# A change to a kernel

A Trainium2 kernel in Tile. Each change is traced through the code before it is run; then its result is given, and at the end why.

## The inputs

From the reference program:

~~~python
D_MODEL = 1024
BATCH = 1
SEQ = 512
DEPTH = 2
N_GROUPS = 4
HEADS = 4
HEAD_DIM = 64
D_GROUP = HEADS * HEAD_DIM
D_MIX = N_GROUPS * D_GROUP
D_FF = 2816
Q_BLOCK = 128
ROPE_THETA = 10000.0
MLA_Q_RANK = 256
MLA_KV_RANK = 128
MLA_D_NOPE = 64
MLA_D_ROPE = 32
MLA_D_V = 64
NSA_CMP_LEN = 32
NSA_CMP_STRIDE = 16
NSA_SEL_LEN = 64
NSA_N_SEL = 8
NSA_N_INIT = 1
NSA_N_LOCAL = 2
NSA_WINDOW = 512
DSA_TOPK = 256
DSA_IDX_HEADS = 8
DSA_IDX_DIM = 32
DN_ALPHA = (2.0 * DEPTH) ** 0.25
DN_BETA = (8.0 * DEPTH) ** -0.25
LN_EPS = 1e-5
RMS_EPS = 1e-6
NEG_INF = -1e30
FORCE_SCORE = 1e4
D_IN = sum(w for _, w in IN_SPLITS)
kernel_name = 'hybrid_mla_nsa_dsa_stickbreak_block'
_drawn_inputs = setup_inputs
def setup_inputs(seed: int = 0) -> dict:
    key = jax.random.key(seed)
    keys = jax.random.split(key, 32)
    counter = [0]
    def nrm(shape, scale):
        k = keys[counter[0]]
        counter[0] += 1
        return jax.random.normal(k, shape, jnp.float32) * scale
    def gain(shape):
        return 1.0 + nrm(shape, 0.02)
    L, D = DEPTH, D_MODEL
    return {
        'x': nrm((BATCH, SEQ, D), 1.0),
        'ln1_g': gain((L, D)),
        'ln1_b': nrm((L, D), 0.02),
        'ffn1_w1': nrm((L, D, D_FF), D ** -0.5),
        'ffn1_w3': nrm((L, D, D_FF), D ** -0.5),
        'ffn1_w2': nrm((L, D_FF, D), DN_BETA * D_FF ** -0.5),
        'w_in': nrm((L, D, D_IN), D ** -0.5),
        'mla_q_norm': gain((L, MLA_Q_RANK)),
        'mla_w_uq': nrm((L, MLA_Q_RANK, HEADS * (MLA_D_NOPE + MLA_D_ROPE)), MLA_Q_RANK ** -0.5),
        'mla_kv_norm': gain((L, MLA_KV_RANK)),
        'mla_w_ukv': nrm((L, MLA_KV_RANK, HEADS * (MLA_D_NOPE + MLA_D_V)), MLA_KV_RANK ** -0.5),
        'nsa_cmp_pos': nrm((L, NSA_CMP_LEN, HEAD_DIM), 0.1),
        'nsa_cmp_wk1': nrm((L, NSA_CMP_LEN * HEAD_DIM, HEAD_DIM), (NSA_CMP_LEN * HEAD_DIM) ** -0.5),
        'nsa_cmp_wk2': nrm((L, HEAD_DIM, HEAD_DIM), HEAD_DIM ** -0.5),
        'nsa_cmp_wv1': nrm((L, NSA_CMP_LEN * HEAD_DIM, HEAD_DIM), (NSA_CMP_LEN * HEAD_DIM) ** -0.5),
        'nsa_cmp_wv2': nrm((L, HEAD_DIM, HEAD_DIM), HEAD_DIM ** -0.5),
        'group_norm_g': gain((L, D_MIX)),
        'w_out': nrm((L, D_MIX, D), DN_BETA * D_MIX ** -0.5),
        'ln2_g': gain((L, D)),
        'ln2_b': nrm((L, D), 0.02),
        'ffn2_w1': nrm((L, D, D_FF), D ** -0.5),
        'ffn2_w3': nrm((L, D, D_FF), D ** -0.5),
        'ffn2_w2': nrm((L, D_FF, D), DN_BETA * D_FF ** -0.5),
        'ln3_g': gain((L, D)),
        'ln3_b': nrm((L, D), 0.02),
    }
def setup_inputs(seed=0):
    import zlib
    import numpy as np
    out = dict(_drawn_inputs(seed))
    spreads = {}
    factors = {'mla_q_norm': 8.0, 'mla_kv_norm': 5.807, 'group_norm_g': 4.24}
    for name, (base, spread) in spreads.items():
        noise = np.random.default_rng([zlib.crc32(name.encode()), seed]).standard_normal(out[name].shape)
        drawn = base * np.exp(spread * noise) if base else spread * noise
        out[name] = jnp.asarray(drawn.astype(out[name].dtype))
    for name, factor in factors.items():
        out[name] = (out[name] * factor).astype(out[name].dtype)
    return out
~~~

## The kernel

This version passes the check below. Parts that the changes do not touch are left out, as marked.

~~~python
import heapq
import itertools
import numpy as np
import concourse.bass as bass
import concourse.tile as tile
from concourse import mybir
from concourse._compat import with_exitstack
F32 = mybir.dt.float32
F32R = mybir.dt.float32r
BF16 = mybir.dt.bfloat16
AF = mybir.ActivationFunctionType
OP = mybir.AluOpType
AX = mybir.AxisListType.X
P = 128
D = 1024
S = 512
NB = S // P
KD = D // P
DEPTH = 2
DFF = 2816
NM = DFF // P
PARTS = (6, 6, 5, 5)
EARLY = (3, 3)
REST = (6, 5, 5)
ALPHA = float((2.0 * DEPTH) ** 0.25)
NEG = -1e30
GONE = -3e38
SWAP = [(i + 16) % 32 for i in range(32)]
WA = 468
WB = 416
NT = 13
(T_IQ0, T_IQ1, T_KX, T_SQ0, T_SQ1, T_SK0, T_SK1, T_NQ0, T_NQ1, T_CMP, T_KSW, T_DQ0, T_DQ1) = range(NT)
class View:
    __slots__ = ("buf", "chain", "arr")
    def __init__(self, buf, chain, arr):
        self.buf, self.chain, self.arr = buf, chain, arr
    @property
    def shape(self):
        return self.arr.shape
    def __getitem__(self, idx):
        return View(self.buf, self.chain + (("__getitem__", (idx,), {}),), self.arr[idx])
    def split(self, n):
        a = self.arr
        s = np.lib.stride_tricks.as_strided(a, (a.shape[0], n, a.shape[1] // n),
                                            (a.strides[0], a.strides[1] * (a.shape[1] // n), a.strides[1]))
        return View(self.buf, self.chain + (("rearrange", ("p (a b) -> p a b",), {"a": n}),), s)
    def bitcast(self, dt):
        return View(self.buf, self.chain + (("bitcast", (dt,), {}),), self.arr)
    def to_broadcast(self, shape):
        return View(self.buf, self.chain + (("to_broadcast", (shape,), {}),), np.broadcast_to(self.arr, shape))
    def via(self, fn, shape):
        return View(self.buf, self.chain + ((fn, (), {}),), np.broadcast_to(self.arr[:1, :1].reshape([1] * len(shape)), shape))
# ... lines 53 to 55 left out
        if b.psum or any(callable(c[0]) for c in self.chain):
            return (0, P, 0, b.width // w, 0, w)
        a = self.arr
        at = a.__array_interface__["data"][0] - b.base
# ... lines 60 to 71 left out
    def ap(self):
        x = self.buf.real
        for name, args, kw in self.chain:
            x = name(x) if callable(name) else getattr(x, name)(*args, **kw)
        return x
class Buf:
    __slots__ = ("tag", "dtype", "width", "inner", "base", "psum", "real", "ops", "left", "order", "keep", "shape", "placed", "slot")
    def __init__(self, tag, shape, dtype):
        self.tag, self.dtype, self.psum = tag, dtype, tag.psum
        self.width = int(np.prod(shape[1:]))
        self.inner = int(np.prod(shape[2:])) if len(shape) > 2 else self.width
        one = np.zeros(1, np.int8)
# ... lines 84 to 92 left out
    def bind(self):
        t = self.tag
        t.count += 1
        flat = t.pool.tile([P, t.width if self.dtype == t.dtype else self.width], self.dtype,
                           tag=f"{t.name}{self.slot}", bufs=1, name=f"{t.name}{self.slot}_{t.count}")
        r = flat[:, :self.width]
        if len(self.shape) == 3:
            r = r.rearrange("p (a b) -> p a b", a=self.shape[1])
        elif len(self.shape) == 4:
            r = r.rearrange("p (a b c) -> p a b c", a=self.shape[1], b=self.shape[2])
        self.real = r
class Tag:
    def __init__(self, pool, name, bufs, width, dtype, psum, reserve):
        self.pool, self.name, self.bufs, self.width, self.dtype, self.psum = pool, name, bufs, width, dtype, psum
        self.free, self.made, self.next, self.waiting, self.count = bufs, [], 0, {}, 0
        self.slots = list(range(bufs))
        self.reserve = bufs if reserve is None else reserve
class Op:
    __slots__ = ("eng", "fn", "args", "kw", "cost", "costs", "level", "prio", "succ", "need", "ready", "bufs", "dma", "idx", "start", "work", "ln", "queued")
class Plan:
    HOP, STEP = 210, 60
    TICK, WARM = 3413, 3060
    def __init__(self, nc):
        self.nc = nc
        self.ops = []
        self.acc = {}
        self.shift = 0
        self.ln = False
        self.vector, self.scalar, self.gpsimd, self.tensor, self.sync = (
            Recorder(self, e) for e in ("vector", "scalar", "gpsimd", "tensor", "sync"))
    def either(self, *engines):
        return Recorder(self, "/".join(engines))
    def tag(self, pool, name, bufs, shape, dtype=None, psum=False, reserve=None):
        return Tag(pool, name, bufs, int(np.prod(shape)), dtype or F32, psum, reserve)
    def buf(self, tag, shape, dtype=None, at=None):
        dtype = dtype or F32
        b = Buf(tag, [P] + list(shape), dtype)
        arr = b.ops[0]
        b.ops = []
        return View(b, (), arr)
    def add(self, eng, fn, args, kw):
        o = Op()
        o.eng, o.fn, o.args, o.kw = eng, fn, args, kw
        o.idx, o.start = len(self.ops), None
        o.prio = o.idx + self.shift
        o.succ, o.need, o.ready, o.bufs = [], 0, 0, []
        writes = [args[0]] if args and isinstance(args[0], View) else []
        reads = [a for a in list(args[1:]) + list(kw.values()) if isinstance(a, View)]
        if kw.get("accum_out") is not None:
            reads = [r for r in reads if r is not kw["accum_out"]]
            writes.append(kw["accum_out"])
        o.costs = {e: cost(e, fn, args, kw) for e in eng.split("/")}
        o.cost, o.dma = o.costs[eng.split("/")[0]]
        o.ln, o.queued = self.ln, set()
        o.work = work(fn, args) if eng == "tensor" else 0
        preds = {}
        for v, w in [(r, False) for r in reads] + [(x, True) for x in writes]:
            b, reg = v.buf, v.region()
            log = self.acc.setdefault(id(b), {})
            for other in list(log):
                if not (other[0] < reg[1] and reg[0] < other[1] and other[2] < reg[3] and reg[2] < other[3]
                        and other[4] < reg[5] and reg[4] < other[5]):
                    continue
                writers, readers = log[other]
                for p in writers:
                    if p is not o:
                        preds[p.idx] = p
                if w or b.psum:
                    for p in readers:
                        if p is not o and (w or p.eng != eng or "/" in eng):
                            preds[p.idx] = p
                if w and (reg[0] <= other[0] and other[1] <= reg[1] and reg[2] <= other[2] and other[3] <= reg[3]
                          and reg[4] <= other[4] and other[5] <= reg[5]):
                    del log[other]
            log.setdefault(reg, ([], []))[0 if w else 1].append(o)
            if not b.ops:
                assert w, (fn, "reads a buffer that nothing wrote")
                b.order = len(b.tag.made)
                b.tag.made.append(b)
            if not b.ops or b.ops[-1] is not o:
                b.ops.append(o)
                o.bufs.append(b)
        for p in preds.values():
            p.succ.append(o)
        o.need = len(preds)
        self.ops.append(o)
        return o
    def gap(self, o, q):
        if q.eng == o.eng and o.dma is None:
            return 0 if o.eng == "tensor" else self.STEP
        return self.HOP
# ... lines 184 to 197 left out
        def push(o):
            if o.start is None:
                for e in o.costs:
                    if e not in o.queued:
                        o.queued.add(e)
                        heapq.heappush(heaps[e], (o.prio, o.idx, o))
        def eligible(o):
            for b in o.bufs:
                t = b.tag
                if b.placed:
                    continue
                if t.free <= (0 if t.made[t.next] is b else t.reserve):
                    t.waiting[o.idx] = o
                    return False
            return True
        def wake(t, now):
            while t.next < len(t.made) and t.made[t.next].placed:
                t.next += 1
            if t.free:
                for x in t.waiting.values():
                    push(x)
                t.waiting.clear()
# ... lines 220 to 290 left out
    def emit(self, tc):
        order = self.schedule()
        table = None
        with tc.manual_schedule():
            for o in order:
                if o.eng == "scalar" and o.fn == "activation":
                    old, table = table, next_table(table, o.args[2], o.ln)
                    if old != table and table != "silu":
                        self.nc.scalar.preload_act_table_set(table)
                for b in o.bufs:
                    if b.real is None:
                        b.bind()
                args = [a.ap() if isinstance(a, View) else a for a in o.args]
                kw = {k: a.ap() if isinstance(a, View) else a for k, a in o.kw.items()}
                if o.eng == "scalar" and o.fn == "tensor_copy":
                    self.nc.scalar.activation(*args, AF.Copy)
                elif o.fn == "relu":
                    if o.eng == "scalar":
                        self.nc.scalar.activation(*args, AF.Relu)
                    else:
                        self.nc.vector.tensor_scalar(*args, 0.0, None, op0=OP.max)
                elif o.fn == "scaled":
                    if o.eng == "scalar":
                        self.nc.scalar.activation(*args[:2], AF.Copy, scale=args[2])
                    else:
                        self.nc.vector.tensor_scalar(*args, None, op0=OP.mult)
                else:
                    getattr(getattr(self.nc, o.eng), o.fn)(*args, **kw)
def next_table(table, f, ln):
    if f == AF.Silu:
        return "silu"
    if f == AF.Tanh:
        return "exp_and_others"
    if f == AF.Ln or (f == AF.Exp and (ln or table in (None, "silu"))):
        return "natural_log_exp_and_others" if ln or f == AF.Ln else "exp_and_others"
    return table
class Recorder:
    def __init__(self, plan, eng):
        self.plan, self.eng = plan, eng
    def __getattr__(self, fn):
        return lambda *args, **kw: self.plan.add(self.eng, fn, args, kw)
def cost(eng, fn, args, kw):
    def n(v):
        return int(np.prod(v.shape[1:]))
# ... lines 335 to 350 left out
    psum = any(v.buf.psum for v in wide)
# ... lines 352 to 360 left out
    fast = fn in ("tensor_scalar", "tensor_copy", "memset", "relu", "scaled") and not psum
    column = any(isinstance(a, View) and n(a) == 1 for a in args[1:]) and w > 1
    return 68 + w * (0.52 if fast else 1.042) + 60 * column, None
def work(fn, args):
    if fn == "transpose":
        return 256 * args[1].shape[0] / P
    n = int(np.prod(args[2].shape[1:]))
    return n * args[1].shape[0] / P * (4 if args[2].buf.dtype == F32 else 1)
@with_exitstack
def block_kernel(ctx, tc, ins, out, dbg=None):
    nc = tc.nc
    pl = Plan(nc)
    V, A, G, PE, SP = pl.vector, pl.scalar, pl.gpsimd, pl.tensor, pl.sync
    AV, VG = pl.either("scalar", "vector"), pl.either("vector", "gpsimd")
    sb = ctx.enter_context(tc.tile_pool(name="sb", bufs=1))
    ps = ctx.enter_context(tc.tile_pool(name="ps", bufs=1, space=bass.MemoryType.PSUM))
    t_pm = pl.tag(ps, "pm", 2, [512], psum=True, reserve=0)
    t_ps = pl.tag(ps, "ps", 2, [512], psum=True, reserve=2)
    t_pt = pl.tag(ps, "pt", 2, [512], psum=True, reserve=0)
    t_po = pl.tag(ps, "po", 2, [512], psum=True, reserve=0)
    t_raw = pl.tag(sb, "raw", 3, [1024], reserve=3)
    t_hi = pl.tag(sb, "whi", 6, [1024], F32R, reserve=2)
    t_lo = pl.tag(sb, "wlo", 6, [1024], F32R, reserve=2)
    t_T = pl.tag(sb, "T", 18, [512], reserve=4)
    t_e = pl.tag(sb, "e", 7, [512], reserve=1)
    t_ln = pl.tag(sb, "ln", 2, [1024])
    t_y = pl.tag(sb, "y", 4, [256], reserve=1)
    t_yh = pl.tag(sb, "yh", 2, [256], F32R)
    t_yl = pl.tag(sb, "yl", 2, [256], F32R)
    t_s = pl.tag(sb, "s", 28, [16], reserve=7)
    singles = {}
    def single(name, shape, dt=F32):
        if name not in singles:
            n = int(np.prod(shape))
            singles[name] = pl.tag(sb, name, 1, [n], dt)
        return pl.buf(singles[name], shape, dt)
    def load(dst, src):
        SP.dma_start(dst, src)
    move = load
    def dump(name, ap):
        if dbg is not None and name in dbg:
            SP.dma_start(dbg[name], ap)
    def pm():
        return pl.buf(t_pm, [512])
    def psc():
        return pl.buf(t_ps, [512])
    def ptr():
        return pl.buf(t_pt, [512])
    def po():
        return pl.buf(t_po, [512])
    def ht(dt=F32):
        return pl.buf(t_T, [512], dt)
    def tmp():
        return pl.buf(t_e, [512])
    def small(n):
        return pl.buf(t_s, [n])
    def wunit(src, n=1024, cuts=1):
        raw, hi, lo = pl.buf(t_raw, [1024]), pl.buf(t_hi, [1024], F32R), pl.buf(t_lo, [1024], F32R)
        for i in range(cuts):
            c = slice(i * n // cuts, (i + 1) * n // cuts)
            rv = raw[:, c]
            load(rv.split(src.shape[1]) if len(src.shape) == 3 else rv, src if cuts == 1 else src[:, c])
            AV.tensor_copy(hi[:, c], raw[:, c])
            VG.tensor_tensor(lo[:, c], raw[:, c], hi[:, c].bitcast(F32), op=OP.subtract)
        return hi, lo
    def mm3(o, l, r, start, stop):
        PE.matmul(o, l[0], r[0], start=start, stop=False)
        PE.matmul(o, l[0], r[1], start=False, stop=False)
        PE.matmul(o, l[1], r[0], start=False, stop=stop)
    ident, identb = single("ident", [P]), single("identb", [P], BF16)
    maskd, masks, maskw = single("maskd", [P], BF16), single("masks", [P], BF16), single("maskw", [512], BF16)
    maskc = single("maskc", [NB, 32], BF16)
    ropet = single("ropet", [NB, 2, 32])
    epow, ones = single("epow", [4]), single("ones", [1])
    def constants():
        for b in range(NB):
            zr = pl.buf(t_ln, [D])
            load(zr, ins["x"][b * P:(b + 1) * P, :])
            G.tensor_scalar(z[:, b, :], zr, ALPHA, 0.0, op0=OP.mult, op1=OP.add)
        load(ident, ins["c_ident"])
        V.tensor_copy(identb, ident)
        mraw = pl.buf(t_raw, [1024])
        load(mraw, ins["c_mask"])
        V.tensor_copy(maskd, mraw[:, 384:512])
        V.tensor_copy(masks, mraw[:, 512:640])
        V.tensor_copy(maskw, mraw[:, 0:512])
        V.tensor_copy(maskc, mraw[:, 640:768].split(NB))
        load(ropet, ins["c_ropet"])
        V.memset(epow, -0.5)
        V.memset(ones, 1.0)
    xhi = single("xhi", [KD, 512], F32R)
    xlo = single("xlo", [KD, 512], F32R)
    z = single("z", [NB, D])
    def rsqrt(v, n, eps):
        t = small(n)
        V.tensor_scalar(t, v, eps, None, op0=OP.add)
        y = small(n)
        G.tensor_tensor(y, t, epow[:, :n], op=OP.pow)
        q = small(n)
        V.tensor_tensor(q, y, y, op=OP.mult)
        V.tensor_tensor(q, q, t, op=OP.mult)
        V.tensor_scalar(q, q, -0.5, 1.5, op0=OP.mult, op1=OP.add)
        r = small(n)
        V.tensor_tensor(r, y, q, op=OP.mult)
        return r
    def load_x():
        xr = single("rg", [4, 512])
        ln = None
        for k in range(KD):
            if k in (4, 6):
                ln = pl.buf(t_ln, [2, 512])
            r = xr[:, k, :] if k < 4 else ln[:, k % 2, :]
            load(r, ins["xT"][:, k, :])
            A.tensor_copy(xhi[:, k, :], r)
            V.tensor_tensor(xlo[:, k, :], r, xhi[:, k, :].bitcast(F32), op=OP.subtract)
    def ln_load(g, b):
        gb = single("rg", [2, D])
        load(gb[:, 0, :], g[None, :].to_broadcast([P, D]))
        load(gb[:, 1, :], b[None, :].to_broadcast([P, D]))
        return gb
    def to_xT(b, src, n):
        pt = ptr()
        for j in range(4):
            k = n * 4 + j
            PE.transpose(pt[:, j * P:(j + 1) * P], src[:, k * P:(k + 1) * P], ident)
        ks, ts = slice(n * 4, n * 4 + 4), slice(b * P, (b + 1) * P)
        pv = pt.split(4)
        AV.tensor_copy(xhi[:, ks, ts], pv)
        V.tensor_tensor(xlo[:, ks, ts], pv, xhi[:, ks, ts].bitcast(F32), op=OP.subtract)
    def ln_block(b, gb, last):
        st = pl.buf(t_s, [2, 6])
        for n in range(2):
            V.bn_stats(st[:, n, :], z[:, b, n * 512:(n + 1) * 512])
        mv = small(2)
        V.bn_aggr(mv, st)
        r = rsqrt(mv[:, 1:2], 1, 1e-5)
        y = pl.buf(t_ln, [D])
        for n in range(2):
            s = slice(n * 512, (n + 1) * 512)
            V.scalar_tensor_tensor(y[:, s], z[:, b, s], mv[:, 0:1], gb[:, 0, s], op0=OP.subtract, op1=OP.mult)
            V.scalar_tensor_tensor(y[:, s], y[:, s], r, gb[:, 1, s], op0=OP.mult, op1=OP.add)
            if last:
                SP.dma_start(out[b * P:(b + 1) * P, s], y[:, s])
            else:
                to_xT(b, y, n)
        if not last:
            G.tensor_scalar(z[:, b, :], y, ALPHA, 0.0, op0=OP.mult, op1=OP.add)
        return y
    def up(w, sl):
        p = pm()
        n = sl.stop - sl.start
        for k in range(KD):
            ks = slice(k * P, (k + 1) * P)
            mm3(p[:, :n], (w[0][:, ks], w[1][:, ks]), (xhi[:, k, sl], xlo[:, k, sl]), k == 0, k == KD - 1)
        return p
    def act(ps, h, sl):
        n = sl.stop - sl.start
        s = tmp()
        A.activation(s[:, :n], ps[0][:, :n], AF.Silu)
        V.tensor_tensor(s[:, :n], s[:, :n], ps[1][:, :n], op=OP.mult)
        AV.tensor_copy(h[0][:, sl], s[:, :n])
        VG.tensor_tensor(h[1][:, sl], s[:, :n], h[0][:, sl].bitcast(F32), op=OP.subtract)
    def down(b, n, hs, w2s, t0=0, scale=0.5):
        ts = slice(b * P - t0, (b + 1) * P - t0)
        ns = slice(n * 512, (n + 1) * 512)
        p = pm()
        for c in range(len(hs)):
            mm3(p, (hs[c][0][:, ts], hs[c][1][:, ts]), (w2s[c][0][:, ns], w2s[c][1][:, ns]), c == 0, c == len(hs) - 1)
        V.scalar_tensor_tensor(z[:, b, ns], p, scale, z[:, b, ns], op0=OP.mult, op1=OP.add)
    def ffn_half(w13, w2, half):
        m = 0
        for np_ in EARLY:
            hs = []
            for c in range(np_):
# ... lines 535 to 544 left out
                else:
                    A.activation(s[:, :n], p0[:, :n], AF.Tanh, scale=0.5)
                    V.scalar_tensor_tensor(s[:, :n], s[:, :n], 1.0, p0[:, :n], op0=OP.add, op1=OP.mult)
                V.tensor_tensor(s[:, :n], s[:, :n], p1[:, :n], op=OP.mult)
                AV.tensor_copy(hh[:, 0, :], s[:, :n])
                VG.tensor_tensor(hh[:, 1, :], s[:, :n], hh[:, 0, :].bitcast(F32), op=OP.subtract)
                hs.append((hh[:, 0, :], hh[:, 1, :]))
                yield
            w2s = [wunit(w2[(m + c) * P:(m + c + 1) * P, :]) for c in range(np_)]
            for b in (2 * half, 2 * half + 1):
                for n in range(2):
                    down(b, n, hs, w2s, half * 256, 0.5 if half else 0.25)
                    yield
            m += np_
    def ffn(w13, w2, g, bb, m, parts, halves, last):
        first = m == 0 and not halves
        for pi, np_ in enumerate(parts):
            hs = []
            c0 = 0
            if pi == 0 and halves:
                ws = [[wunit(w13[m + c, :, i]) for i in range(2)] for c in range(2)]
                hs = [(ht(F32R), ht(F32R)) for c in range(2)]
                for half in halves:
                    sl = slice(half * 256, half * 256 + 256)
                    for c in range(2):
                        act([up(w, sl) for w in ws[c]], hs[c], sl)
                c0 = 2
            for c in range(c0, np_):
                ws = [wunit(w13[m + c, :, 0], cuts=2 if m + c == 0 and first else 1)]
                if m + c == 0 and first:
                    load_x()
                ws.append(wunit(w13[m + c, :, 1]))
                h = (ht(F32R), ht(F32R))
                act([up(w, slice(0, 512)) for w in ws], h, slice(0, 512))
                hs.append(h)
                if m + c == 1 and first:
                    constants()
            if pi == len(parts) - 1:
                gb = ln_load(g, bb)
            w2s = [wunit(w2[(m + c) * P:(m + c + 1) * P, :]) for c in range(np_)]
            for b in range(NB):
                for n in range(2):
                    down(b, n, hs, w2s)
                if pi == len(parts) - 1:
                    ln_block(b, gb, last)
            m += np_
    def projT(w, rows=P):
        u = wunit(w)
        p = pm()
        for k in range(KD):
            ks = slice(k * P, (k + 1) * P)
            mm3(p, (u[0][:, ks], u[1][:, ks]), (xhi[:, k, :], xlo[:, k, :]), k == 0, k == KD - 1)
        return p
    def evac(p, t=None, scale=None):
        t = ht() if t is None else t
        if scale is None:
            AV.tensor_copy(t, p)
        else:
            AV.scaled(t, p, scale)
        return t
    def roped(zs, spans):
        sw, o = tmp(), ht()
        rope = rope_now[0]
        for r0, rn, tb in spans:
            rs = slice(r0, r0 + rn)
            V.stream_shuffle(sw[rs, :], zs[rs, :], SWAP)
            V.tensor_tensor(o[rs, :], zs[rs, :], rope[rs, tb, :], op=OP.mult)
            VG.tensor_tensor(sw[rs, :], sw[rs, :], rope[rs, tb + 1, :], op=OP.mult)
            VG.tensor_tensor(o[rs, :], o[rs, :], sw[rs, :], op=OP.add)
        return o
    TH, TI = 0, 2
    rope_now = [None]
    def proj_rope(w, spans, scale=None):
        return roped(evac(projT(w), tmp(), scale), spans)
    FULL_H = [(0, P, TH)]
    FULL_I = [(0, P, TI)]
    def transposed(pt_sb, src, n):
        p = ptr()
        for j in range(n // P):
            PE.transpose(p[:, j * P:(j + 1) * P], src[:, j * P:(j + 1) * P], ident)
        return p
# ... lines 626 to 648 left out
    def heads(t):
        return t.split(4)
    def bc(t):
        return t[:, :, None].to_broadcast([P, 4, 64])
    def ytile():
        return pl.buf(t_y, [256])
# ... lines 655 to 657 left out
        A.activation(scr, y, AF.Square, scale=1.0 / 16.0, accum_out=ss)
        r = rsqrt(ss, 1, 1e-6)
        pt = ptr()
# ... lines 661 to 675 left out
    def weave(main, *others):
        due = [0.0] * len(others)
        for _ in main:
            for i, (gen, rate) in enumerate(others):
                due[i] += rate
                while due[i] >= 1:
                    due[i] -= 1
                    next(gen, None)
    def drain(gen):
        for _ in gen:
            pass
    def mixer(l, filler):
        pl.ln = True
# ... lines 689 to 693 left out
        def wout(g):
            return [wunit(wo[(2 * g + c) * P:(2 * g + c + 1) * P, :]) for c in range(2)]
        def half(h):
            return slice((h % 2) * 64, (h % 2) * 64 + 64)
        def queries(x):
            out = []
            for i in range(2):
                own, other = half(i), half(i + 1)
                t = ht(F32R)
                AV.tensor_copy(t[own, :], x[own, :])
                VG.tensor_tensor(t[other, :], x[own, :], t[own, :].bitcast(F32), op=OP.subtract)
                out.append(t)
            return out
        def keys(x, i):
            own, other = half(i), half(i + 1)
            hi, lo = ht(F32R), ht(F32R)
            AV.tensor_copy(hi[own, :], x[own, :])
            AV.tensor_copy(hi[other, :], x[own, :])
            for r in (own, other):
                VG.tensor_tensor(lo[r, :], x[own, :], hi[own, :].bitcast(F32), op=OP.subtract)
            return hi, lo
        vt = single("vt", [NB, WA])
        us = [wunit(ins["wA"][l, j], 2 * WA) for j in range(4)]
        for b in range(NB):
            ts = slice(b * P, (b + 1) * P)
            p = pm()
            for k in range(KD):
                u, c0 = us[k // 2], (k % 2) * WA
                mm3(p[:, :WA], (xhi[:, k, ts], xlo[:, k, ts]), (u[0][:, c0:c0 + WA], u[1][:, c0:c0 + WA]),
                    k == 0, k == KD - 1)
            AV.tensor_copy(vt[:, b, :], p[:, :WA])
        V_SLC, V_WIN, V_DSA, V_SB, V_G, V_IW = 0, 64, 128, 192, 448, 460
        gates = single("gates", [NB, 12])
        A.activation(gates, vt[:, :, V_G:V_G + 12], AF.Exp, scale=-1.0)
        V.tensor_scalar(gates, gates, 1.0, None, op0=OP.add)
        V.reciprocal(gates, gates)
        iw = single("iw", [NB, 8])
        V.tensor_scalar(iw, vt[:, :, V_IW:V_IW + 8], 1.0 / 16.0, None, op0=OP.mult)
        bias = [None] + [single(f"acc{b}", [(b + 1) * P]) for b in range(1, NB)]
        dk = []
        ix, iqs = [], []
        def index_proj():
            kx = proj_rope(wT[T_KX], [(0, 64, TH), (64, 64, TI)])
            dk.extend(keys(kx, 0))
            k4, ik = tmp(), ht(F32R)
            ix.append(ik)
            move(k4[0:64, :], kx[64:128, :])
            move(k4[64:128, :], kx[64:128, :])
            AV.tensor_copy(ik, k4)
            for r in (slice(32, 64), slice(96, 128)):
                V.tensor_tensor(ik[r, :], k4[r, :], ik[r, :].bitcast(F32), op=OP.subtract)
            yield
            for c in range(2):
                qr = proj_rope(wT[T_IQ0 + c], FULL_I)
                yield
                for h in range(4):
                    q4, qs = tmp(), ht(F32R)
                    for i in range(4):
                        move(q4[i * 32:(i + 1) * 32, P:], qr[h * 32:(h + 1) * 32, P:])
                    AV.tensor_copy(qs[:, P:], q4[:, P:])
                    V.tensor_tensor(qs[64:128, P:], q4[64:128, P:], qs[64:128, P:].bitcast(F32), op=OP.subtract)
                    iqs.append(qs)
                yield
# ... lines 757 to 786 left out
        def sb_proj():
            for c in range(2):
                sq.append(evac(projT(wT[T_SQ0 + c]), scale=0.125))
                yield
                sk.append(evac(projT(wT[T_SK0 + c])))
                yield
# ... lines 793 to 824 left out
        M_SCALE = float(96.0 ** -0.5)
        mv = single("mv", [NB, 256])
        def mla_proj():
# ... lines 828 to 831 left out
            for b in range(NB):
# ... lines 833 to 846 left out
                AV.scaled(cn[:, 256:384], p[:, 256:384], r[:, 1:2])
                kr = p[:, 384:416].split(2)
                t2 = scr[:, 384:416].split(2)
                V.tensor_tensor(cn[:, 384:416], p[:, 384:416], ropet[:, b, 0, :], op=OP.mult)
                V.tensor_tensor(t2, kr[:, ::-1, :], ropet[:, b, 1, :].split(2), op=OP.mult)
                V.tensor_tensor(cn[:, 384:416], cn[:, 384:416], scr[:, 384:416], op=OP.add)
                pt = ptr()
                for c in range(3):
                    PE.transpose(pt[:, c * P:(c + 1) * P], cn[:, c * P:(c + 1) * P], ident)
                PE.transpose(pt[0:32, 384:512], cn[:, 384:416], ident)
                AV.scaled(cqT[0][:, ts], pt[:, 0:128], gc[:, 8:9])
                AV.scaled(cqT[1][:, ts], pt[:, 128:256], gc[:, 9:10])
                AV.scaled(ckT[:, ts], pt[:, 256:384], gc[:, 10:11])
                AV.tensor_copy(krT[0:32, ts], pt[0:32, 384:512])
                yield
            uq = pl.buf(t_raw, [1024])
            load(uq[:, :768].split(2), ins["uq"][l])
            uk = pl.buf(t_raw, [1024])
            load(uk[:, :512], ins["ukv"][l])
            mq.extend(ht() for h in range(4))
            mk.extend(ht() for h in range(4))
            for c in (2, 0, 1):
                p = pm()
                for k in range(2):
                    PE.matmul(p, uq[:, k * 384 + c * P:k * 384 + (c + 1) * P], cqT[k], start=(k == 0), stop=(k == 1))
                if c == 2:
                    qr = roped(evac(p, tmp(), M_SCALE), FULL_I)
                    for h in range(4):
                        move(mq[h][64:96, :], qr[h * 32:(h + 1) * 32, :])
# ... lines 876 to 908 left out
        def nsa_proj():
# ... lines 910 to 912 left out
            for c in range(2):
                x = proj_rope(wT[T_NQ0 + c], FULL_H, 0.125)
                nx.append(x)
                nq.extend(queries(x))
                yield
            ksw = proj_rope(wT[T_KSW], FULL_H)
            nk.extend((keys(ksw, 0), keys(ksw, 1)))
            yield
            cm = ht()
            pos = cm[:, 2 * P:2 * P + 32]
            load(pos, ins["cpos"][l])
            w2c, hg4 = cm[:, 0:P], cm[:, P:2 * P]
            load(w2c, ins["wkv2"][l])
            zw = pl.buf(t_ln, [1024])
            def residues(t, rs, r0):
                def fn(x):
                    a = x[rs, r0:]
                    return bass.AP(a.tensor, a.offset, [list(a.ap[0]), [1, 8], [16, 32]])
                return t.via(fn, (64, 8, 32))
            ph = []
            for i, (t, rs) in enumerate(((zr, slice(0, 64)), (zc, slice(64, 128)))):
                zi = zw[:, i * 272:(i + 1) * 272].split(8)
                AV.tensor_copy(zi[0:64, :, 0:32], residues(t, rs, 0))
                AV.tensor_copy(zi[64:128, :, 0:32], residues(t, rs, 8))
                V.tensor_copy(zi[:, :, 32:34], pos.split(2)[:, i, :].split(8))
                wc = pl.buf(t_raw, [1024])
                load(wc, ins["wkv1"][l, i])
                p = pm()
                for r in range(8):
                    PE.matmul(p[:, :34], wc[:, r * P:(r + 1) * P], zi[:, r, :], start=(r == 0), stop=(r == 7))
                ph.append(p)
            yield
            gel = cm[:, 320:512].split(6)
            kc = gel[:, 3:5, :]
            V.memset(gel, 0.0)
# ... lines 948 to 950 left out
            V.tensor_copy(sh[64:128], ph[1][0:64, 0:33])
            for rs, p, c in ((slice(0, 64), ph[0], 0), (slice(64, 128), ph[1], 1)):
                V.tensor_tensor(hx[rs], p[rs, c:c + 31], sh[rs, 0:31], op=OP.add)
                V.tensor_tensor(bc1[rs], p[rs, 32 + c:33 + c], sh[rs, 32:33], op=OP.add)
# ... lines 955 to 994 left out
        def nsa_attend(blocks):
            w_nsa = wout(1)
            kslc, kwin, ec = nk
            for b in blocks:
                n = (b + 1) * P
                ts = slice(b * P, (b + 1) * P)
                oc = po()
                PE.matmul(oc[:, :256], ec[:, ts], vc, start=True, stop=True)
                y = ytile()
                V.tensor_tensor(heads(y), heads(oc[:, :256]), bc(rc[:, b, :]), op=OP.mult)
                yield
                for g, (kk, v0) in enumerate(((kslc, V_SLC), (kwin, V_WIN))):
                    o = po()
                    rs = small(4)
                    yield from attend(b, lambda h: [(nq[h][:, ts], k[:, :n]) for k in kk],
                                      lambda h, j: vt[:, j, v0:v0 + 64], None, o, rs)
                    V.tensor_tensor(rs, rs, gates[:, b, 4 + 4 * g:8 + 4 * g], op=OP.mult)
                    t = ytile()
                    V.tensor_tensor(heads(t), heads(o[:, :256]), bc(rs), op=OP.mult)
                    VG.tensor_tensor(y, y, t, op=OP.add)
                dump(f"y_b{l}_{b}", y)
                group_out(b, y, gc[:, 2:4], w_nsa)
                yield
        dq = []
        def dsa_proj():
            for c in range(2):
                dq.extend(queries(proj_rope(wT[T_DQ0 + c], FULL_H, 0.125)))
                yield
        def dsa_attend(blocks, gb):
            w_dsa = wout(2)
            for b in blocks:
                n = (b + 1) * P
                ts = slice(b * P, (b + 1) * P)
                o = po()
                rs = small(4)
                yield from attend(b, lambda h: [(dq[h][:, ts], k[:, :n]) for k in dk],
                                  lambda h, j: vt[:, j, V_DSA:V_DSA + 64], None if b == 0 else bias[b][:, :n], o, rs)
                y = ytile()
                V.tensor_tensor(heads(y), heads(o[:, :256]), bc(rs), op=OP.mult)
                dump(f"y_c{l}_{b}", y)
                group_out(b, y, gc[:, 4:6], w_dsa)
                yield
                yy = ln_block(b, gb, False)
                dump(f"x2{l}_{b}", yy)
                yield
        def chain(*gens):
            for g in gens:
                yield from g
# ... lines 1043 to 1045 left out
        mp = mla_proj()
        weave(sb_attend(range(NB)), (isc, 1.5), (mp, 0.3), (chooser, 0))
        drain(isc)
        drain(mp)
        pl.ln = False
        npj, dpj = nsa_proj(), dsa_proj()
        weave(mla_attend((1, 0, 3, 2)), (npj, 0.3), (chooser, 1.3))
        drain(npj)
        weave(nsa_attend((0, 1)), (dpj, 0.15), (chooser, 0.8))
        drain(dpj)
        gb = ln_load(ins["ln2_g"][l], ins["ln2_b"][l])
        while bias[1].buf.dtype != BF16:
            next(chooser)
        weave(dsa_attend((1, 0), gb), (chooser, 0.5))
        weave(nsa_attend((3, 2)), (filler, 0.15), (chooser, 0.7))
        drain(chooser)
        weave(dsa_attend((3, 2), gb), (filler, 0.3))
        drain(filler)
    for l in range(DEPTH):
        ffn(ins["f1w13"][l], ins["f1w2"][l], ins["ln1_g"][l], ins["ln1_b"][l], 0, PARTS, (0, 1) if l else None, False)
        mixer(l, ffn_half(ins["f2w13"][l], ins["f2w2"][l], 0))
        weave(ffn_half(ins["f2w13"][l], ins["f2w2"][l], 1))
        ffn(ins["f2w13"][l], ins["f2w2"][l], ins["ln3_g"][l], ins["ln3_b"][l], sum(EARLY), REST, None, l == DEPTH - 1)
    pl.emit(tc)
    return pl
P64 = np.r_[0:16, 32:48, 16:32, 48:64]
def _head_cols(off, n):
    return np.concatenate([off + h * 64 + P64 for h in range(n)])
def _chunks():
    c = [np.arange(1452, 1580), np.arange(1580, 1708),
         np.r_[1324 + P64, 1708:1740, 1708:1740],
         np.arange(1748, 1876), np.arange(1876, 2004), np.arange(2004, 2132), np.arange(2132, 2260),
         _head_cols(416, 2), _head_cols(544, 2),
         np.r_[672 + P64, 736:800],
         np.r_[800 + P64, 928 + P64],
         _head_cols(1068, 2), _head_cols(1196, 2)]
    return np.concatenate(c)
COLS_A = np.r_[864:928, 992:1056, 1388:1452, 2260:2516, 1056:1068, 1740:1748]
COLS_B = np.r_[0:416]
def _rope(dim):
    inv = (10000.0 ** (-np.arange(0, dim, 2, dtype=np.float32) / np.float32(dim)).astype(np.float64)).astype(np.float32)
    ang = (np.arange(S, dtype=np.float32)[:, None] * inv[None, :]).astype(np.float64)
    return np.cos(ang).astype(np.float32), np.sin(ang).astype(np.float32)
def _constants():
# ... lines 1090 to 1093 left out
    hs = np.concatenate([-sh, sh], 1).T[P64]
    ic = np.concatenate([ci, ci], 1).T
    isn = np.concatenate([-si, si], 1).T
    rope = np.stack([np.tile(hc, (2, 1)), np.tile(hs, (2, 1)), np.tile(ic, (4, 1)), np.tile(isn, (4, 1))], 1)
# ... lines 1098 to 1110 left out
def layout(inputs):
    g = {k: np.asarray(v) for k, v in inputs.items()}
    L = DEPTH
# ... lines 1114 to 1137 left out
    def pairs(a):
        return a.reshape(L, 2, 2, 8, 64, -1).transpose(0, 2, 4, 3, 1, 5).reshape(L, P, 8, 2, -1)
# ... lines 1140 to 1142 left out
    w2 = np.concatenate([g["nsa_cmp_wk2"][:, :, P64], g["nsa_cmp_wv2"]], 1)
    o["wkv2"] = np.concatenate([w2, w2], 2)
    return {k: np.ascontiguousarray(v) for k, v in o.items()}
def kernel(**inputs):
# ... lines 1147 to 1150 left out
    arrays, ins = {}, {}
    for name, a in lay.items():
        arrays[f"in_{name}_dram"] = a
        ins[name] = nc.dram_tensor(f"in_{name}_dram", a.shape, mybir.dt.from_np(a.dtype), kind="ExternalInput").ap()
    out = nc.dram_tensor("out_0_dram", (S, D), F32, kind="ExternalOutput").ap()
# ... lines 1156 to 1160 left out
~~~

## The check

Each version is built for the chip and then run in the instruction-level simulator with its race detector on. The run must end, and the outputs must be finite and agree with the reference within bounds. A version can fail by a data race, a semaphore race, a deadlock, NaN or inf, wrong values, a read of memory that it has not written, or a refusal by the build. The simulator fills memory that was never written with NaN and refuses most reads of bytes that still belong to an earlier tile. Tile gives a tile its slot at its first write; tiles of one tag take their slots in the order in which the code first writes them, while other ready work may be reordered; a deadlock over slots is found when the kernel is built.

## Change 1, to the kernel above

~~~diff
--- before.py
+++ after.py
@@ -19,9 +19,10 @@
 DEPTH = 2
 DFF = 2816
 NM = DFF // P
-PARTS = (6, 6, 5, 5)
+PARTS = (6, 4, 4, 4, 4)
 EARLY = (3, 3)
-REST = (6, 5, 5)
+REST = (4, 4, 4, 4)
+WRES = 4
 ALPHA = float((2.0 * DEPTH) ** 0.25)
 NEG = -1e30
 GONE = -3e38
@@ -374,21 +375,18 @@
     AV, VG = pl.either("scalar", "vector"), pl.either("vector", "gpsimd")
     sb = ctx.enter_context(tc.tile_pool(name="sb", bufs=1))
     ps = ctx.enter_context(tc.tile_pool(name="ps", bufs=1, space=bass.MemoryType.PSUM))
-    t_pm = pl.tag(ps, "pm", 2, [512], psum=True, reserve=0)
+    t_pm = pl.tag(ps, "pm", 2, [512], psum=True, reserve=1)
     t_ps = pl.tag(ps, "ps", 2, [512], psum=True, reserve=2)
-    t_pt = pl.tag(ps, "pt", 2, [512], psum=True, reserve=0)
-    t_po = pl.tag(ps, "po", 2, [512], psum=True, reserve=0)
-    t_raw = pl.tag(sb, "raw", 3, [1024], reserve=3)
-    t_hi = pl.tag(sb, "whi", 6, [1024], F32R, reserve=2)
-    t_lo = pl.tag(sb, "wlo", 6, [1024], F32R, reserve=2)
+    t_pt = pl.tag(ps, "pt", 2, [512], psum=True, reserve=1)
+    t_po = pl.tag(ps, "po", 2, [512], psum=True, reserve=1)
+    t_W = pl.tag(sb, "W", 17, [1024], reserve=WRES)
     t_T = pl.tag(sb, "T", 18, [512], reserve=4)
     t_e = pl.tag(sb, "e", 7, [512], reserve=1)
-    t_ln = pl.tag(sb, "ln", 2, [1024])
     t_y = pl.tag(sb, "y", 4, [256], reserve=1)
     t_yh = pl.tag(sb, "yh", 2, [256], F32R)
     t_yl = pl.tag(sb, "yl", 2, [256], F32R)
     t_s = pl.tag(sb, "s", 28, [16], reserve=7)
-    singles = {}
+    singles = {n: pl.tag(sb, n, 1, [w]) for n, w in (("mv", 4 * 256), ("acc23", 7 * P))}
     def single(name, shape, dt=F32):
         if name not in singles:
             n = int(np.prod(shape))
@@ -415,14 +413,18 @@
     def small(n):
         return pl.buf(t_s, [n])
     def wunit(src, n=1024, cuts=1):
-        raw, hi, lo = pl.buf(t_raw, [1024]), pl.buf(t_hi, [1024], F32R), pl.buf(t_lo, [1024], F32R)
+        raw, hi, low = pl.buf(t_W, [1024]), pl.buf(t_W, [1024], F32R), pl.buf(t_W, [1024], F32R)
         for i in range(cuts):
             c = slice(i * n // cuts, (i + 1) * n // cuts)
             rv = raw[:, c]
             load(rv.split(src.shape[1]) if len(src.shape) == 3 else rv, src if cuts == 1 else src[:, c])
-            AV.tensor_copy(hi[:, c], raw[:, c])
-            VG.tensor_tensor(lo[:, c], raw[:, c], hi[:, c].bitcast(F32), op=OP.subtract)
-        return hi, lo
+            parts(hi[:, c], low[:, c], raw[:, c])
+        return hi, low
+    def f32(v):
+        return v.bitcast(F32)
+    def parts(hi, lo, x):
+        AV.tensor_copy(hi, f32(x))
+        VG.tensor_tensor(lo, f32(x), f32(hi), op=OP.subtract)
     def mm3(o, l, r, start, stop):
         PE.matmul(o, l[0], r[0], start=start, stop=False)
         PE.matmul(o, l[0], r[1], start=False, stop=False)
@@ -434,12 +436,12 @@
     epow, ones = single("epow", [4]), single("ones", [1])
     def constants():
         for b in range(NB):
-            zr = pl.buf(t_ln, [D])
+            zr = pl.buf(t_W, [D])
             load(zr, ins["x"][b * P:(b + 1) * P, :])
             G.tensor_scalar(z[:, b, :], zr, ALPHA, 0.0, op0=OP.mult, op1=OP.add)
         load(ident, ins["c_ident"])
         V.tensor_copy(identb, ident)
-        mraw = pl.buf(t_raw, [1024])
+        mraw = pl.buf(t_W, [1024])
         load(mraw, ins["c_mask"])
         V.tensor_copy(maskd, mraw[:, 384:512])
         V.tensor_copy(masks, mraw[:, 512:640])
@@ -468,15 +470,14 @@
         ln = None
         for k in range(KD):
             if k in (4, 6):
-                ln = pl.buf(t_ln, [2, 512])
+                ln = pl.buf(t_W, [2, 512])
             r = xr[:, k, :] if k < 4 else ln[:, k % 2, :]
             load(r, ins["xT"][:, k, :])
             A.tensor_copy(xhi[:, k, :], r)
             V.tensor_tensor(xlo[:, k, :], r, xhi[:, k, :].bitcast(F32), op=OP.subtract)
-    def ln_load(g, b):
-        gb = single("rg", [2, D])
-        load(gb[:, 0, :], g[None, :].to_broadcast([P, D]))
-        load(gb[:, 1, :], b[None, :].to_broadcast([P, D]))
+    def ln_load(g, b, gb):
+        load(gb[0], g[None, :].to_broadcast([P, D]))
+        load(gb[1], b[None, :].to_broadcast([P, D]))
         return gb
     def to_xT(b, src, n):
         pt = ptr()
@@ -494,11 +495,11 @@
         mv = small(2)
         V.bn_aggr(mv, st)
         r = rsqrt(mv[:, 1:2], 1, 1e-5)
-        y = pl.buf(t_ln, [D])
+        y = pl.buf(t_W, [D])
         for n in range(2):
             s = slice(n * 512, (n + 1) * 512)
-            V.scalar_tensor_tensor(y[:, s], z[:, b, s], mv[:, 0:1], gb[:, 0, s], op0=OP.subtract, op1=OP.mult)
-            V.scalar_tensor_tensor(y[:, s], y[:, s], r, gb[:, 1, s], op0=OP.mult, op1=OP.add)
+            V.scalar_tensor_tensor(y[:, s], z[:, b, s], mv[:, 0:1], gb[0][:, s], op0=OP.subtract, op1=OP.mult)
+            V.scalar_tensor_tensor(y[:, s], y[:, s], r, gb[1][:, s], op0=OP.mult, op1=OP.add)
             if last:
                 SP.dma_start(out[b * P:(b + 1) * P, s], y[:, s])
             else:
@@ -556,9 +557,75 @@
                     down(b, n, hs, w2s, half * 256, 0.5 if half else 0.25)
                     yield
             m += np_
-    def ffn(w13, w2, g, bb, m, parts, halves, last):
+    def token_sums():
+        q = lambda x, i, j: x[:, 4 * i:4 * i + 4, 256 * j:256 * j + 256]
+        b = {(i, j): (q(xhi, i, j), q(xlo, i, j)) for i in range(2) for j in range(2)}
+        raw = [pl.buf(t_W, [1024]).split(4) for i in range(4)]
+        rg, vt = single("rg", [2, 4, 256], F32R), single("vt", [2, 4, 256], F32R)
+        t1, t2, t3 = (rg[:, 0], rg[:, 1]), (vt[:, 0], vt[:, 1]), b[0, 1]
+        t4h, t4l = [ht(F32R).split(2) for i in range(2)], [ht(F32R).split(2) for i in range(2)]
+        def add(o, x, y, op=OP.add):
+            VG.tensor_tensor(o, f32(x), f32(y), op=op)
+        b12, b11, b22, b21 = raw
+        add(b12, *b[0, 1])
+        add(b11, *b[0, 0])
+        add(b22, *b[1, 1])
+        add(b21, *b[1, 0])
+        s1, s2, s3, s4 = b11, b22, b12, b21
+        add(s1, b12, b11, OP.subtract)
+        add(s3, b22, b12, OP.subtract)
+        add(s2, b22, s1, OP.subtract)
+        add(s4, b21, s2, OP.subtract)
+        for t, x in ((t2, s2), (t1, s1), (t3, s3)):
+            parts(t[0], t[1], x)
+        for i in range(2):
+            parts(t4h[i], t4l[i], s4[:, 2 * i:2 * i + 2])
+        cut = lambda t: [(t[0][:, k], t[1][:, k]) for k in range(4)]
+        t4 = [(t4h[k // 2][:, k % 2], t4l[k // 2][:, k % 2]) for k in range(4)]
+        return cut(b[0, 0]), cut(b[1, 0]), cut(b[1, 1]), cut(t1), cut(t2), cut(t3), t4
+    def up_pair(w13, m, xs, h):
+        b11, b21, b22, t1, t2, t3, t4 = xs
+        r1, r2, s12, s34 = (pl.buf(t_W, [1024]) for i in range(4))
+        h1, l1, h12, l12, h34, l34, hl = (pl.buf(t_W, [1024], F32R) for i in range(7))
+        load(r1, w13[m, :, 0])
+        load(r2, w13[m, :, 1])
+        lo, up_ = slice(0, 512), slice(512, 1024)
+        VG.tensor_tensor(s12[:, lo], r2[:, lo], r2[:, up_], op=OP.add)
+        VG.tensor_tensor(s12[:, up_], s12[:, lo], r1[:, lo], op=OP.subtract)
+        VG.tensor_tensor(s34[:, up_], r1[:, up_], s12[:, up_], op=OP.subtract)
+        VG.tensor_tensor(s34[:, lo], r1[:, lo], r2[:, lo], op=OP.subtract)
+        parts(h1, l1, r1)
+        parts(h12, l12, s12)
+        parts(h34, l34, s34)
+        parts(hl[:, lo], hl[:, up_], r2[:, up_])
+        A_, B, C, Q = psc().split(2), po().split(2), ptr(), pm()
+        u = single(("mv", "acc23")[m % 2], [3, 256])
+        tt = tmp()
+        t = tt.split(2)
+        def product(o, hi, low, xt):
+            for k in range(4):
+                ks = slice(k * P, (k + 1) * P)
+                mm3(o, (hi[:, ks], low[:, ks]), xt[k], k == 0, k == 3)
+        product(A_[:, 0], h1[:, lo], l1[:, lo], b11)
+        A.tensor_copy(t[:, 1], A_[:, 0])
+        product(B[:, 0], h1[:, up_], l1[:, up_], b21)
+        product(B[:, 1], h12[:, up_], l12[:, up_], t2)
+        V.tensor_tensor(u[:, 0:2], B, t[:, 1:2].to_broadcast([P, 2, 256]), op=OP.add)
+        A.activation(t[:, 0], u[:, 0], AF.Silu)
+        product(C[:, :256], h12[:, lo], l12[:, lo], t1)
+        product(A_[:, 1], h34[:, lo], l34[:, lo], t3)
+        V.tensor_tensor(u[:, 0], A_[:, 1], u[:, 1], op=OP.add)
+        V.tensor_tensor(u[:, 2:0:-1], u[:, 0:2], C[:, None, :256].to_broadcast([P, 2, 256]), op=OP.add)
+        product(Q[:, :256], hl[:, lo], hl[:, up_], t4)
+        product(Q[:, 256:], h34[:, up_], l34[:, up_], b22)
+        V.tensor_tensor(u[:, 0:2], u[:, 0:2], Q.split(2), op=OP.add)
+        A.activation(t[:, 1], u[:, 1], AF.Silu)
+        VG.tensor_tensor(t, t, u[:, 0:3:2], op=OP.mult)
+        parts(h[0], h[1], tt)
+    def ffn(w13, w2, g, bb, m, groups, halves, last):
         first = m == 0 and not halves
-        for pi, np_ in enumerate(parts):
+        xs = None if m == 0 else token_sums()
+        for pi, np_ in enumerate(groups):
             hs = []
             c0 = 0
             if pi == 0 and halves:
@@ -570,6 +637,13 @@
                         act([up(w, sl) for w in ws[c]], hs[c], sl)
                 c0 = 2
             for c in range(c0, np_):
+                if xs is None and (m + c > 1 or not first):
+                    xs = token_sums()
+                if xs is not None:
+                    h = (ht(F32R), ht(F32R))
+                    up_pair(w13, m + c, xs, h)
+                    hs.append(h)
+                    continue
                 ws = [wunit(w13[m + c, :, 0], cuts=2 if m + c == 0 and first else 1)]
                 if m + c == 0 and first:
                     load_x()
@@ -579,13 +653,13 @@
                 hs.append(h)
                 if m + c == 1 and first:
                     constants()
-            if pi == len(parts) - 1:
-                gb = ln_load(g, bb)
+            if pi == len(groups) - 1:
+                gb = ln_load(g, bb, [pl.buf(t_W, [D]) for i in range(2)])
             w2s = [wunit(w2[(m + c) * P:(m + c + 1) * P, :]) for c in range(np_)]
             for b in range(NB):
                 for n in range(2):
                     down(b, n, hs, w2s)
-                if pi == len(parts) - 1:
+                if pi == len(groups) - 1:
                     ln_block(b, gb, last)
             m += np_
     def projT(w, rows=P):
@@ -712,7 +786,7 @@
             for r in (own, other):
                 VG.tensor_tensor(lo[r, :], x[own, :], hi[own, :].bitcast(F32), op=OP.subtract)
             return hi, lo
-        vt = single("vt", [NB, WA])
+        vt = single("vt", [NB, 512])
         us = [wunit(ins["wA"][l, j], 2 * WA) for j in range(4)]
         for b in range(NB):
             ts = slice(b * P, (b + 1) * P)
@@ -721,7 +795,7 @@
                 u, c0 = us[k // 2], (k % 2) * WA
                 mm3(p[:, :WA], (xhi[:, k, ts], xlo[:, k, ts]), (u[0][:, c0:c0 + WA], u[1][:, c0:c0 + WA]),
                     k == 0, k == KD - 1)
-            AV.tensor_copy(vt[:, b, :], p[:, :WA])
+            AV.tensor_copy(vt[:, b, :WA], p[:, :WA])
         V_SLC, V_WIN, V_DSA, V_SB, V_G, V_IW = 0, 64, 128, 192, 448, 460
         gates = single("gates", [NB, 12])
         A.activation(gates, vt[:, :, V_G:V_G + 12], AF.Exp, scale=-1.0)
@@ -729,7 +803,8 @@
         V.reciprocal(gates, gates)
         iw = single("iw", [NB, 8])
         V.tensor_scalar(iw, vt[:, :, V_IW:V_IW + 8], 1.0 / 16.0, None, op0=OP.mult)
-        bias = [None] + [single(f"acc{b}", [(b + 1) * P]) for b in range(1, NB)]
+        a23 = single("acc23", [7 * P])
+        bias = [None, single("acc1", [2 * P]), a23[:, 0:3 * P], a23[:, 3 * P:7 * P]]
         dk = []
         ix, iqs = [], []
         def index_proj():
@@ -859,9 +934,9 @@
                 AV.scaled(ckT[:, ts], pt[:, 256:384], gc[:, 10:11])
                 AV.tensor_copy(krT[0:32, ts], pt[0:32, 384:512])
                 yield
-            uq = pl.buf(t_raw, [1024])
+            uq = pl.buf(t_W, [1024])
             load(uq[:, :768].split(2), ins["uq"][l])
-            uk = pl.buf(t_raw, [1024])
+            uk = pl.buf(t_W, [1024])
             load(uk[:, :512], ins["ukv"][l])
             mq.extend(ht() for h in range(4))
             mk.extend(ht() for h in range(4))
@@ -923,7 +998,7 @@
             load(pos, ins["cpos"][l])
             w2c, hg4 = cm[:, 0:P], cm[:, P:2 * P]
             load(w2c, ins["wkv2"][l])
-            zw = pl.buf(t_ln, [1024])
+            zw = pl.buf(t_W, [1024])
             def residues(t, rs, r0):
                 def fn(x):
                     a = x[rs, r0:]
@@ -935,7 +1010,7 @@
                 AV.tensor_copy(zi[0:64, :, 0:32], residues(t, rs, 0))
                 AV.tensor_copy(zi[64:128, :, 0:32], residues(t, rs, 8))
                 V.tensor_copy(zi[:, :, 32:34], pos.split(2)[:, i, :].split(8))
-                wc = pl.buf(t_raw, [1024])
+                wc = pl.buf(t_W, [1024])
                 load(wc, ins["wkv1"][l, i])
                 p = pm()
                 for r in range(8):
@@ -1053,7 +1128,8 @@
         drain(npj)
         weave(nsa_attend((0, 1)), (dpj, 0.15), (chooser, 0.8))
         drain(dpj)
-        gb = ln_load(ins["ln2_g"][l], ins["ln2_b"][l])
+        gb = single("rg", [2, D])
+        gb = ln_load(ins["ln2_g"][l], ins["ln2_b"][l], [gb[:, 0, :], gb[:, 1, :]])
         while bias[1].buf.dtype != BF16:
             next(chooser)
         weave(dsa_attend((1, 0), gb), (chooser, 0.5))
~~~

### Trace

Step 1. The hunks, in order.
- `PARTS` becomes (6,4,4,4,4), `REST` (4,4,4,4), and `WRES = 4` is new.
- PSUM tags `pm`, `pt`, `po` go from reserve 0 to 1. Tags `raw`(3), `whi`(6), `wlo`(6), `ln`(2) merge into `W`, 17 slots. `mv` and `acc23` are created early.
- `wunit` draws three `W` buffers; `f32` and `parts` are helpers. `constants`, `load_x` and `ln_block` use `W`; `ln_load` takes its destinations.
- `token_sums` and `up_pair` are new: seven products replace eight.
- `ffn` gets `groups`, `xs`, and gain/bias in `W`. `vt` becomes [4,512]; `acc2` and `acc3` become slices of `acc23`; `uq`, `uk`, `zw`, `wc` move to `W`; the mixer gain stays in `rg`.

Step 2. Chunk counts. 6+4+4+4+4 = 22 = `NM`. `EARLY` gives 6 and `REST` 16, again 22. Every `m` is visited once.

Step 3. Space. Old: 3+6+6+2 = 17 slots of 4096 B; `W` is 17 of 4096 B. `acc2`+`acc3` = 1536+2048 = 3584 B = 7·128·4, and `mv` stays 4096 B. Only `vt` grows, 7488 to 8192 B. `t_T`, `t_e`, `rg` are unchanged in size. Growth is 704 B. The printed buffers sum to about 204 KiB of about 208 KiB: xhi/xlo 32, z 16, W 68, T 36, e 14, y/yh/yl 8, s 1.75, rg 8, vt 8, mv 4, acc 4.5, constants and small ones near 4. Some singles are in lines left out, so the total cannot be formed exactly.

Step 4. Do names and dtypes agree? `rg` is first made by `load_x` as F32, 2048 wide; `token_sums` asks F32R [2,4,256], also 2048. `bind` uses `self.width` when dtypes differ, the same 8192 B. `vt` is first made F32R at 2048 and later asked F32 [4,512], 2048. `u` is 768 wide, inside 1024 (`mv`) and 896 (`acc23`). `parts` no longer clashes inside `ffn`, whose argument is now `groups`.

Step 5. Algebra. Let A11, A12 be the k halves of `r1`, A21, A22 those of `r2`, and Bij k half i, token half j. `s12` = (A21+A22, that minus A11) = (S1, S2). `s34` low = A11−A21 = S3, up = A12−S2 = S4. In `token_sums`, s1 = B12−B11 lands on b11; s3 = B22−B12 on b12, after s1 has read b12; s2 = B22−s1 on b22, after s3 has read b22; s4 = B21−s2. That last is the negative of the usual T4, so its product must be added. It is: `V.tensor_tensor(u[:, 0:2], u[:, 0:2], Q.split(2), op=OP.add)`.

Step 6. `up_pair` values. The B drain gives u0 = P2+P1 = C11 and u1 = P6+P1. `t[:,0]` = Silu(C11). Then u0 = P7+u1, and the reversed write gives u2 = u0+P5 = C22, u1 = u1+P5. The Q drain gives u0 = C21 and u1 = C12. `t[:,1]` = Silu(C12), and `u[:, 0:3:2]` supplies C21 and C22. Both halves match silu(gate)·up.

Step 7. Does `u[:, 2:0:-1]` overlap its input harmfully? The output goes u2 first, then u1; the input goes u0, then u1. u2 is not an input, and u1 is read at the element where it is written. The Trainium skill's VectorE page gives fp32 `tensor_tensor` only the one-element mode, so no second port runs ahead. `region` for a negative SBUF step is partly left out. Even if it misplaced the write, the same op reads `u[:, 0:2]`; it therefore follows the P7 write, and the Q drain's write to `u[:, 0:2]` follows it through that read. The last read of u2 follows the Q drain through u0.

Step 8. PSUM. B holds two groups in one bank, as do A_ and Q. The PSUM page of the Trainium skill says a second `first_mm` clears the whole bank's bits, which would break an open first group. Can the scheduler interleave them? `region` returns the full buffer for PSUM, so each matmul is an overlapping writer and enters `preds`. The groups run one after another, and data survives a clear of bits. `A.tensor_copy(t[:, 1], A_[:, 0])` must precede the second A_ group by the same test, so no two engines meet in that bank. Each drain has one PSUM tensor input, and GpSimd gets none.

Step 9. Is the overwritten x needed? `t3 = b[0, 1]` replaces a quarter of `xhi`/`xlo`. The add into b12 reads it first. Later in `ffn` only `up_pair` reads x, with b11, b21, b22. With `halves`, `up` runs on chunks 0 and 1 before `token_sums`. For m = 6 both `ffn_half` passes are recorded earlier. The last group's `ln_block` rewrites all of xhi/xlo.

Step 10. Lifetimes of singles. `rg` and `vt` from `token_sums` last until the last `up_pair`; gain/bias now sit in `W`, so `ln_load` does not wait on `rg`. The mixer takes them afterwards. `mv` and `acc23` alternate between chunks and are placed in recorded order. `bias[2]` and `bias[3]` share one buffer; its slices have distinct columns. `choose` and `index_scores` are left out.

Step 11. `T` slots. `token_sums` holds 4; six chunks hold 12; 16 of 18. The singles make the pairs place their `h` nearly in order.

Step 12. `W` slots. A non-head buffer needs free > 4, so prefetch may hold 13. `token_sums` needs 4 raws: exactly 4 remain. `up_pair` with r1, r2 already held: s12, s34, h1, l1 use 4; r1 frees, h12 enters; P1 and P2 free h1 and l1; l12 enters, s12 frees, and the chain goes on.

Step 13. The `w2s` group of four is harder. With 4 raws and 9 later loads held, free runs 4→3→2→1 over three pairs; hi3 takes the last, and lo3 has none. `down` cannot release hi0 before all four pairs exist. That state would be stuck. Is it reached? Later loads need free > 4 while the group's copies are pending. Slots return as products end on the tensor engine, and a ready head copy takes them under `0 if t.made[t.next] is b`. The loop of `schedule` is left out, so this is not closed by a printed line; it is possible, not certain.

Step 14. New operand forms, `C[:, None, :256].to_broadcast` and `t[:, 1:2].to_broadcast`, resemble `t[:, :, None].to_broadcast`; a reversed slice already stands in `kr[:, ::-1, :]`. F32R operands are all written as F32R by `parts`.

Step 15. Weighing. Algebra, PSUM order and the reuse of x hold. The riskiest new access is the pair of groups in one bank, closed by the full-buffer `region` for PSUM. The remaining doubt is slot exhaustion in `W` with reserve 4, seen at build time if at all. The forecast is a pass, with deadlock as the runner-up.

Verdict before the run: it passes the check (chance of passing: 69 in 100).

### Result

The version passed the check.

## Why change 1 passed

A near version was refused by the build:

~~~text
AssertionError: tensor_tensor: in0 and in1 cannot both be in PSUM; an instruction reads at most one non-scalar input from PSUM (copy one to SBUF first)
  line 1232, in kernel: block_kernel(tc, ins, out)
  line 1144, in block_kernel: pl.emit(tc)
  line 319, in emit: getattr(getattr(self.nc, o.eng), o.fn)(*args, **kw)
~~~

From that version to this one:

~~~diff
--- before.py
+++ after.py
@@ -608,7 +608,8 @@
                 mm3(o, (hi[:, ks], low[:, ks]), xt[k], k == 0, k == 3)
         product(A_[:, 0], h1[:, lo], l1[:, lo], b11)
+        A.tensor_copy(t[:, 1], A_[:, 0])
         product(B[:, 0], h1[:, up_], l1[:, up_], b21)
         product(B[:, 1], h12[:, up_], l12[:, up_], t2)
-        V.tensor_tensor(u[:, 0:2], B, A_[:, 0:1].to_broadcast([P, 2, 256]), op=OP.add)
+        V.tensor_tensor(u[:, 0:2], B, t[:, 1:2].to_broadcast([P, 2, 256]), op=OP.add)
         A.activation(t[:, 0], u[:, 0], AF.Silu)
         product(C[:, :256], h12[:, lo], l12[:, lo], t1)
~~~

The easiest place to break is the first drain of `up_pair`. It adds two results that both come out of the matmul: P1 in `A_[:, 0]` and the pair in `B`, each a PSUM buffer. The near version read both in one instruction, `V.tensor_tensor(u[:, 0:2], B, A_[:, 0:1].to_broadcast([P, 2, 256]), op=OP.add)`. The build stopped at emit with "in0 and in1 cannot both be in PSUM".

This version first runs `A.tensor_copy(t[:, 1], A_[:, 0])`. `t` is a view of `tmp()`, which draws from `t_e` in SBUF. The add then takes `t[:, 1:2]`, leaving `B` as its only PSUM input. The three later drains pair `A_[:, 1]`, `C` or `Q` with `u`, a single in SBUF. The Silu that overwrites `t[:, 1]` is recorded after the add, so `add` orders it behind that read.

The deciding rule is stated by the message. The Trainium skill's PSUM page agrees: a VectorE instruction takes at most one tensor input from PSUM, and the second reads as zeros with no error. The near version on a chip: not run.

The two accumulation groups in `B`, `A_` and `Q` stay sequential because `region` returns the whole buffer for PSUM.

The trace in hindsight. The forecast was right. Step 8 decided it: "Each drain has one PSUM tensor input" is exactly what the near version lacked, and its sequencing of groups follows from `add`.

Step 9 is false in "The last group's `ln_block` rewrites all of xhi/xlo": with `last` true it stores to `out` and never calls `to_xT`; nothing reads them afterwards. Step 14 is false in "F32R operands are all written as F32R by `parts`": the `b11`, `b21`, `b22` operands are slices of `xhi` and `xlo`, written in `load_x` or `to_xT`.

Step 13 leaned on the left-out loop of `schedule`. The result settles that this build met no deadlock over `W`, and that space sufficed, which step 3 left open. Step 7 left the negative step in `region` open.

To carry over. When a change combines several matmul results on VectorE, trace each tensor input of each drain to its pool, through any view or broadcast, and check that at most one lies in PSUM.
